# A change to a kernel

A Trainium2 kernel in raw Bass. Each change is traced through the code before it is run; then its result is given, and at the end why.

## The inputs

From the reference program:

~~~python
D_MODEL = 1024
BATCH = 1
SEQ = 256
DEPTH = 2
CHUNK = 64
Q_BLOCK = 128
HEAD_DIM = 64
D_MIX = D_MODEL
A_HEADS = 6
A_LEFT_CHUNKS = 8
A_REL_MAX = 128
A_NUM_REL = CHUNK + A_REL_MAX
B_HEADS = 5
IDX_HEADS = 8
IDX_DIM = 32
TOPK_MAX = 256
C_HEADS = 5
C_Q_RANK = 384
C_KV_RANK = 256
C_NOPE = 64
C_ROPE = 32
C_V = 64
D_FF = 2816
ROPE_THETA = 10000.0
EPS = 1e-6
NEG = -1e30
A_W = A_HEADS * HEAD_DIM
B_W = B_HEADS * HEAD_DIM
C_W = C_HEADS * C_V
IN_SIZES = (A_W, A_W, A_W, B_W, B_W, B_W, IDX_HEADS * IDX_DIM, IDX_DIM, IDX_HEADS,
            C_Q_RANK, C_KV_RANK, C_ROPE)
D_IN = 3 * A_W + 3 * B_W + IDX_HEADS * IDX_DIM + IDX_DIM + IDX_HEADS + C_Q_RANK + C_KV_RANK + C_ROPE
DEPTH_2 = 1
CTX_LEN = 256
GRID_W = 64
ML_WIDTH = D_MODEL // 2
ML_HEADS = 4
ML_HEAD_DIM = ML_WIDTH // ML_HEADS
ML_CHUNK = 128
GLA_WIDTH = D_MODEL - ML_WIDTH
GLA_HEADS = 4
GLA_DV = GLA_WIDTH // GLA_HEADS
GLA_KEY_WIDTH = GLA_WIDTH // 2
GLA_DK = GLA_KEY_WIDTH // GLA_HEADS
GLA_RANK = 16
def setup_inputs(seed=0):
    out = dict(first_inputs(seed))
    for name, value in second_inputs(seed + 1).items():
        if name != "x":
            out[name + "_2"] = value
    return out
def setup_inputs(seed=0):
    import zlib
    import numpy as np
    out = dict(_drawn_inputs(seed))
    spreads = {}
    factors = {'a_rel_bias': 3.405,
     'c_q_norm': 8.0,
     'c_kv_norm': 6.835,
     'ffn2_norm': 3.423,
     'b_mod_2': 2.813,
     'norm1_g_2': 7.836,
     'ml_norm_g_2': 64.0,
     'gla_alpha_b_2': 7.131,
     'gla_norm_g_2': 21.65,
     'norm2_g_2': 52.08,
     'norm_f_g_2': 8.463,
     'ml_conv_w_2': 6.406}
    for name, (base, spread) in spreads.items():
        noise = np.random.default_rng([zlib.crc32(name.encode()), seed]).standard_normal(out[name].shape)
        drawn = base * np.exp(spread * noise) if base else spread * noise
        out[name] = jnp.asarray(drawn.astype(out[name].dtype))
    for name, factor in factors.items():
        out[name] = (out[name] * factor).astype(out[name].dtype)
    return out
~~~

## The kernel

This version passes the check below. Parts that the changes do not touch are left out, as marked.

~~~python
import numpy as np
import concourse.bass as bass
from concourse import mybir
from contextlib import ExitStack
F32 = mybir.dt.float32
U32 = mybir.dt.uint32
F32R = mybir.dt.float32r
ALU = mybir.AluOpType
ACT = mybir.ActivationFunctionType
AX = mybir.AxisListType
NEG = -1e30
LOW = -3e38
# ... lines 13 to 18 left out
        self.sem, self.n, self.k = sem, 0, 0
    def up(self):
        self.n += 1
        return self.sem, 1
    def last(self):
        return self.sem, self.n
    def next(self):
        self.k += 1
        return self.sem, self.k
    def at(self, n):
        return self.sem, n
class Arrival(Signal):
    def up(self):
        self.n += 16
        return self.sem, 16
    def next(self):
        self.k += 16
        return self.sem, self.k
def shaped(v, shape):
    names = "abcd"[:len(shape)]
    if len(shape) > 1:
        v = v.rearrange("p (" + " ".join(names) + ") -> p " + " ".join(names),
                        **{k: s for k, s in zip(names[:-1], shape)})
    return v
class Region:
    def __init__(self, base, at, end):
        self.base, self.at, self.end = base, at, end
# ... lines 46 to 52 left out
        self.n, self.src, self.shape, self.slot, self.split = n, src, shape, slot, split
        self.stage, self.freed, self.after = stage, freed, after
def build(nc, A, out):
    ctx = ExitStack()
    with ctx:
        def sb(name, *shape, dt=F32):
            return ctx.enter_context(nc.sbuf_tensor(name, list(shape), dt))
# ... lines 60 to 63 left out
        BANK_PAIRS = [ctx.enter_context(nc.psum_tensor(f"PB{i}", [128, 1024], F32)) for i in range(4)]
        PB = [BANK_PAIRS[i // 2][:, i % 2 * 512:(i % 2 + 1) * 512] for i in range(8)]
        NS, SLOT, BIGN = 5, 2240, 18468
        with (nc.sbuf_tensor("RAW", [128, NS * SLOT], F32) as RAW, nc.sbuf_tensor("HTF", [128, 8192], F32) as HTF,
              nc.sbuf_tensor("BIG", [128, BIGN], F32) as BIG, nc.sbuf_tensor("HIF", [128, NS * SLOT], F32) as HIF):
# ... lines 69 to 102 left out
        out_done, bank_full, query_done = sig("out_done"), sig("bank_full"), sig("query_done")
        TILES, tenant = [], [None] * NX
        def plan(src, shape, freed, after, split=True, stage=None, slots=NS):
            some = range(NX if stage is not None else slots)
            i = min(some, key=lambda i: -1 if tenant[i] is None else tenant[i].n)
            t = Tile(len(TILES), src, shape, i, split, stage if i >= NS else None, freed, len(TILES) + after)
            t.before, tenant[i] = tenant[i], t
            size = int(np.prod(shape))
            assert size <= SLOT
            raw, high, low, a, c = MEM[i]
            t.raw, t.h, t.l = (shaped(m[:, x:x + size], shape) for m, x in ((raw, a), (high, c), (low, a)))
            t.visit = 1 if t.before is None else t.before.visit + 1
            t.splits = sum(u.split for u in TILES) + 1
            TILES.append(t)
            return t
# ... lines 118 to 120 left out
        def plan_ffn(i):
# ... lines 122 to 126 left out
            got = {"gate": [], "up": [], "down": [], "mod": {}}
            for j in range(11):
# ... lines 129 to 131 left out
                got["gate"].append(plan(wg[:, :, j * 256:(j + 1) * 256], (8, 256), gate_done.at(fs), 3 + m, stage=st))
                got["up"].append(plan(wu[:, :, j * 256:(j + 1) * 256], (8, 256), up_done.at(fs), 2 + m, stage=st))
                if m:
                    n = MODS[i][j - 3]
                    got["mod"][j] = plan(A["c_wmod"][n], (2, 1024), mod_read.at(MOD_READ[n]),
                                         2 if n < 8 else 1, split=False, stage=st)
                got["down"].append(plan(wd[:, 2 * j:2 * j + 2, :], (2, 1024), down_done.at(fs), 3, stage=st))
            return got
        def plan_out(w, base, slots=NS):
            wv = w.rearrange("(k p) n -> p k n", p=128)
            return [plan(wv[:, :, j * 256:(j + 1) * 256], (8, 256), out_done.at(base + j + 5), 1, slots=slots)
                    for j in range(4)]
        HYB_IN = (10, 9, 8, 7, 0, 1, 2, 3, 4, 6, 5)
        def plan_hybrid(l):
            wv = A["w_in"][l].rearrange("(k p) n -> p k n", p=128)
            wo = A["w_out"][l].rearrange("(f p) n -> p f n", p=128)
            got = {"in": []}
            for p, j in enumerate(HYB_IN):
                got["in"].append(plan(wv[:, :, j * 280:(j + 1) * 280], (8, 280), win_done.at(22 * l + 2 * p + 2),
                                      2 if p == 6 else 1))
                if p == 4:
                    got["uq"] = plan(A["c_w_uq"][l].rearrange("(k p) n -> p k n", p=128), (3, 480),
                                     wq_done.at(2 * l + 2), 2)
                if p == 5:
                    got["ukv"] = plan(A["c_w_ukv"][l].rearrange("(k p) n -> p k n", p=128), (2, 640),
                                      wkv_done.at(4 * l + 4), 2)
            got["out"] = [plan(wo[:, rows, :], (2, 1024), chunk_done.at(8 * l + 2 * x + 2), 1)
                          for x, rows in enumerate((slice(0, 2), slice(2, 7, 4), slice(5, 8, 2), slice(3, 5)))]
            return got
        CUTS = [0, 280] + [560 + 256 * i for i in range(13)]
        FILLED2 = (6, 9, 15, 17, 19, 21, 23, 25, 27, 35, 39, 41, 43, 45)
        def query_source(j):
            return A["c_wq"][j].rearrange("p (k n) -> p k n", k=8)
        def plan_second():
            wv = A["c_win"].rearrange("(k p) n -> p k n", p=128)
            got = {"in": []}
            for i in range(14):
# ... lines 169 to 176 stand in the diff
            FFN[2 * l] = plan_ffn(2 * l)
            HYB[l] = plan_hybrid(l)
            FFN[2 * l + 1] = plan_ffn(2 * l + 1)
        SECOND = plan_second()
        FAR_HIGH, FAR_LOW = [], []
        first_of = {i: FFN[i]["gate"][0].n for i in range(4)}
        hi = lo = 0
        for t in TILES:
# ... lines 185 to 191 left out
            while lo < min(t.n + 1 + ahead, hi):
                lo += 1
            assert lo > t.n
            FAR_HIGH.append(hi)
            FAR_LOW.append(lo)
# ... lines 197 to 199 left out
        def highs_upto(e, n):
            while made["high"] < n:
                u = TILES[made["high"]]
                made["high"] += 1
                if u.split:
                    e.wait_ge(slot_in[u.slot].sem, 16 * u.visit)
                    e.activation(u.h, u.raw, ACT.Copy).then_inc(*high_done.up())
        def lows(e, t):
            lows_upto(e, FAR_LOW[t.n])
        def lows_upto(e, n):
            while made["low"] < n:
                u = TILES[made["low"]]
                made["low"] += 1
                if u.split:
                    e.wait_ge(high_done.sem, u.splits)
                    e.tensor_tensor(u.l, u.raw, u.h.bitcast(F32), ALU.subtract).then_inc(*low_done.up())
        def high_piece(e, t, x):
            q = slice(4 * x, 4 * x + 4)
            made["high"] = t.n + 1
            if t.n or x:
                e.wait_ge(slot_in[t.slot].sem, 16 * t.visit)
            else:
                e.wait_ge(half_in.sem, 16)
            e.activation(t.h[:, q, :], t.raw[:, q, :], ACT.Copy).then_inc(*(high_done if x else first_high).up())
# ... lines 224 to 258 left out
        single_in = [arrival(f"single{i}_in") for i in range(4)]
        ident_in, cols_in, x_in = single_in[0], single_in[1], single_in[2:4]
        half_in = ctx_in
        rest_in = arrival("rest_in")
        ones_done = sig("ones_done")
        fn_in, fn_out = sig("fn_in"), sig("fn_out")
        def setup_sync(e, load):
# ... lines 266 to 272 left out
            e.dma_start(t.raw[:, 4:8, :], t.src[:, 4:8, :]).then_inc(*slot_in[t.slot].up())
            load(3)
            e.dma_start(CST[:, 128:768], A["c_cst"][:, 128:768]).then_inc(*rest_in.up())
            e.dma_start(FREE[96:98, 6:16, :], A["c_mask"]).then_inc(*rest_in.up())
# ... lines 277 to 302 left out
        def squares_pieces(e, pieces, hn):
            for b, lo, hi, arrived in pieces:
                e.wait_ge(*arrived)
                e.activation(hn[:, b, lo:hi], X[:, b, lo:hi], ACT.Square, scale=1.0 / 32,
                             accum_out=SQ[:, 2 * b + (lo > 0):2 * b + (lo > 0) + 1]).then_inc(*sq_done.up())
# ... lines 308 to 333 left out
        def normed_scalar(e, pieces, ready, x_before, hn, halves=0):
# ... lines 335 to 338 left out
            for j in range(4):
                q = slice(j * 256, (j + 1) * 256)
                e.activation(hn[:, 0, q], X[:, 0, q], ACT.Copy, scale=RSTD[:, 0:1]).then_inc(*hn_s.up())
# ... lines 342 to 347 left out
        def turn_tensor(e, src, banks, arrived=None, awake=0, upto=8):
# ... lines 349 to 368 left out
        def turn_scalar(e, gain, banks, arriving=None):
            turn_count["s"] += 1
            for kc in range(8):
                e.wait_ge(turned.sem, 8 * (turn_count["s"] - 1) + kc + 1)
                hd, _, ps = turned_views(kc, banks)
                e.activation(hd, ps, ACT.Copy, scale=1.0 if gain is None else gain(kc)).then_inc(*ht_high.up())
# ... lines 375 to 398 left out
        def turn_shifted_scalar(e, name):
            turn_count["s"] += 1
            for kc in range(8):
                e.wait_ge(*ht_shift.next())
                e.activation(HTH[:, kc, 0:256], HTF[:, 4096 + kc * 512:4096 + kc * 512 + 256],
                             ACT.Copy).then_inc(*ht_high.up())
# ... lines 405 to 543 left out
        def ffn_vector(e, i):
# ... lines 545 to 570 left out
            def modulation(t, n, w):
                if w == 0:
                    e.wait_ge(slot_in[t.slot].sem, 16 * t.visit)
# ... lines 574 to 819 left out
        def high_part(e, t, x):
            q = slice(t.src.shape[1] // 2 * x, t.src.shape[1] // 2 * (x + 1))
            assert made["high"] == t.n
            if x == 0:
                e.wait_ge(slot_in[t.slot].sem, 16 * t.visit)
# ... lines 825 to 836 left out
        def hybrid_tensor(e, l):
# ... lines 838 to 840 left out
            for what, *a in ORDER:
# ... lines 842 to 927 left out
                elif what == "score":
# ... lines 929 to 934 left out
                    if i == 1:
                        e.wait_ge(scored.sem, 2 * l + 2)
                        e.wait_ge(rest_in.sem, 32)
# ... lines 938 to 1143 left out
        def hybrid_scalar(e, l):
# ... lines 1145 to 1150 left out
            for what, *a in ORDER:
# ... lines 1152 to 1164 left out
                elif what == "index_turn":
                    highs(e, t["uq"])
                    e.wait_ge(index_turned.sem, 2 * l + 1)
                    e.activation(IQT.rearrange("p k n -> p (k n)"), PB[7][:, 0:512], ACT.Copy).then_inc(*iq_done.up())
                elif what == "uq":
                    highs(e, t["ukv"])
                elif what == "ukv":
                    for b in range(2):
                        for h in range(2):
                            e.wait_ge(*wkv_done.next())
                            e.activation(KV[:, b, h * 320:(h + 1) * 320], PB[KV_BANKS[b][h]][:, 0:320],
                                         ACT.Copy).then_inc(*kv_done.up())
# ... lines 1177 to 1197 left out
                elif what == "probs":
# ... lines 1199 to 1202 left out
                    e.activation(P_T[:, i % 2, :], turned_bank(i)[:, 0:384], ACT.Copy).then_inc(*att_copied.up())
                elif what == "sum":
# ... lines 1205 to 1208 left out
                    e.activation(OT[m % 6][0], PB[7][:, 0:256], ACT.Copy).then_inc(*ot_high.up())
# ... lines 1210 to 1213 left out
        def hybrid_gpsimd(e, l):
            e.wait_ge(rest_in.sem, 32)
# ... lines 1216 to 1246 left out
        reg.at = AT_A + 3084
# ... lines 1248 to 1278 left out
        CTXF = HTF[:, :].rearrange("p (i n) -> p i n", n=512)[:, :, 256:512]
# ... lines 1280 to 1292 left out
        def use(name, dst, width, bank, engine=None, parts=128, scale=1.0, heads=False):
# ... lines 1294 to 1317 left out
        for name, engine in (("VC2", "V"), ("VC3", "S"), ("VD2", "S"), ("VD3", "V"), ("VC0", "V"), ("VC1", "S"), ("VD0", "V")):
# ... lines 1319 to 1360 left out
        def evacuate(e, me, *names):
            for name in names:
# ... lines 1363 to 1366 left out
                elif engine == me:
# ... lines 1368 to 1373 left out
                    else:
                        e.activation(dst, src, ACT.Copy, scale=scale).then_inc(*bank_read_s.up())
# ... lines 1376 to 1841 left out
        def mixer_scalar(e):
# ... lines 1843 to 1860 left out
            def own_keys(n):
                for p in range(2):
# ... lines 1863 to 1865 left out
                    e.activation(PS1[:, 2 * p:2 * p + 2, :].rearrange("p h t -> p (h t)"), PB[4 + p][:, 0:258],
                                 ACT.Copy).then_inc(*intra_read.up())
# ... lines 1868 to 1980 left out
        def gla_tensor(e):
# ... lines 1982 to 2006 left out
            def own(b):
# ... lines 2008 to 2108 left out
        def gla_scalar(e):
            e.wait_ge(bank_read_v.sem, N_READ_V)
            e.activation(MO, MO, ACT.Sigmoid).then_inc(*gated.up())
            for d in (1, 0):
                e.wait_ge(copy_full.sem, 2 * (1 - d) + 1)
                e.activation(KST[d][:, 2:4, :].rearrange("p b t -> p (b t)"), PB[2 * d + 1][:, :],
                             ACT.Copy).then_inc(*copy_s.up())
            e.activation(TT.rearrange("p (b q n) -> p b q n", b=2, q=2), HMV, ACT.Square).then_inc(*squares.up())
            for d in (1, 0):
                e.wait_ge(add_full.sem, 2 - d)
                e.activation(SS[d][0].rearrange("p f t -> p (f t)"), PB[2 * d + 1][:, 0:256], ACT.Copy).then_inc(*carried.up())
# ... lines 2120 to 2145 left out
        def mix_turn_scalar(e):
            for kc in range(4):
                e.wait_ge(turned.sem, 8 * turn_count["s"] + kc + 1)
                hd, _, ps = turned_views(kc, TURN_MIX)
                e.activation(hd, ps, ACT.Copy, scale=mixed_gain(kc)).then_inc(*ht_high.up())
# ... lines 2151 to 2158 left out
        def mix_update(e, b, j):
            bank = mix_bank(b, j)
            xv = X[:, b, j * 256:(j + 1) * 256]
            e.wait_ge(*out_done.next())
# ... lines 2163 to 2232 left out
        def mix_out_tensor(e):
# ... lines 2234 to 2243 left out
            for j in range(4):
                if j < 3:
                    tile_ready(e, SECOND["out"][j])
# ... lines 2247 to 2255 left out
            for j in range(4):
                if j == 0:
# ... lines 2258 to 2260 left out
                    x.then_inc(*out_done.up())
                    gla_turn(1)
                else:
                    if j == 3:
                        tile_ready(e, SECOND["out"][j])
                    part(0, j, 4, 8).then_inc(*out_done.up())
# ... lines 2267 to 2269 left out
        def mix_second(e, j):
            mm3(e, mix_bank(1, j), turned_halves(slice(128, 256)),
                weight_halves(SECOND["out"][j], slice(0, 256))).then_inc(*out_done.up())
        keys_in = arrival("keys_in")
        query_read, score_full, score_read = sig("query_read"), sig("score_full"), sig("score_read")
        late_in = arrival("late_in")
        h2_s, h2_v = sig("h2_s"), sig("h2_v")
        index_done = sig("index_done")
# ... lines 2278 to 2282 left out
        P_HN, QP = reg(2, 1024), reg(2, 2, 256)
        H2 = [BANK_PAIRS[2 * b + 1][:, :] for b in range(2)]
        KEYT, SC, WQ2 = reg(16, 128), reg(8, 2, 128), reg(2048)
        own = Region(BIG, 0, 1024)
        WK, CD, OH = own(2, 256), own(2, 16, 16), reg(4, 16, 16)
        FIRST_WORK, FIRST_PAIRS = CTXF[:, 4, :], CTXF[:, 5, :].rearrange("p (a b) -> p a b", a=16)
        FIRST_SUMS = CTXF[:, 6, 0:64]
        IO16 = reg(16)
        TS, TIF, TI = (reg(2, 2, 16) for _ in range(3))
        BS = reg(2, 8, 16)
        BI, I1, I1F, ID = reg(2, 16), reg(2, 2, 16), reg(4, 16), reg(4, 16)
        IDX = reg(2, 128).bitcast(U32)
        GW, AV = reg(2, 8, 16), reg(2, 128)
        HN = [CTXF[:, 0:4, :], P_HN[:, 1, :].rearrange("p (i n) -> p i n", i=4)]
        LAST_IDX = I1[:, 0, 0, 0:4].bitcast(U32)
        HT_WHOLE = P_HN.rearrange("p b (k t) -> p k b t", t=128)
        SQUARES = QP.rearrange("p a x n -> p (a x n)")
        FNG = P_HN[:, 0, :]
        FNG_ROW = KEYT[0:1, 0:8, :].rearrange("p k t -> p (k t)")
# ... lines 2302 to 2318 stand in the diff
        row_in = [arrival(f"row{i}_in") for i in range(NG)]
        GATHERS = [(p, j) for p in range(8) for j in range(32)]
        BATCHES = [(g,) for g in range(4)] + [(g, g + 1) for g in range(4, 252, 2)] + [(g,) for g in range(252, 256)]
# ... lines 2322 to 2324 left out
        QUERY_READ_AT = {g + 1: u for g, (u, c) in QUERY_AT.items() if c}
        SCORE_AT = {g + 2: u for g, (u, c) in QUERY_AT.items() if c}
        SCORE_READ_AT = {g + 3: u for g, (u, c) in QUERY_AT.items() if c}
# ... lines 2328 to 2331 left out
        for g in range(256):
            if g in QUERY_AT and QUERY_AT[g][1]:
                u = QUERY_AT[g][0]
                if u > 7 and UNITS[u][0] in PLACE_BEHIND:
                    freed += [(i, ("query", u + 1)) for i in PLACE_BEHIND[UNITS[u][0]]]
            freed.append((freed[g][0], ("mix", g + 1)))
        for i, before in freed[:258]:
# ... lines 2339 to 2341 left out
        LAST_Y = PLACES[PLACE_OF[255]][:, 0:512]
        SUM_AT = [127 + 6, 255]
        PIECES = [("norm", 0, 0, 0)] + [("alone", 1, n, 2 + n // 4) for n in range(0, 23, 4)]
# ... lines 2345 to 2351 stand in the diff
        def peer_tensor(e):
            for kc in range(8):
                if kc % 2 == 0:
                    e.wait_ge(*(hn_v if kc % 4 else hn_s).next())
                x = e.transpose(PB[4 + kc // 2][:, kc % 2 * 128:(kc % 2 + 1) * 128], hn_of(0, kc), IDENT)
                if kc % 2:
# ... lines 2358 to 2384 stand in the diff
                for g in range(2):
                    for i in range(4):
                        k = 4 * g + i
                        x = e.transpose(PB[4 * b + 2 + g][:, i * 128:(i + 1) * 128], P_HN[:, b, k * 128:(k + 1) * 128], IDENT)
# ... lines 2389 to 2399 stand in the diff
            mix_second(e, 1)
            mix_second(e, 2)
            mix_second(e, 3)
            e.wait_ge(x_done.sem, X_MIX + 6)
            turned_back(0)
# ... lines 2405 to 2411 stand in the diff
                    x = e.transpose(PB[4 + 2 * (kc // 4)][:, kc % 4 * 128:(kc % 4 + 1) * 128], hn_of(1, kc), IDENT)
                    if kc % 4 == 3:
# ... lines 2414 to 2416 left out
            for g, (p, j) in enumerate(GATHERS):
# ... lines 2418 to 2421 left out
                if g in QUERY_AT:
                    if QUERY_AT[g] == (8, 0):
                        e.wait_ge(h2_s.sem, 12)
                    query(*QUERY_AT[g])
# ... lines 2426 to 2432 stand in the diff
                    for h in range(2):
                        x = e.matmul(PB[4 + h][:, :], ONES[0:1, :], FNG_ROW[:, h * 512:(h + 1) * 512], start=True, stop=True)
# ... lines 2435 to 2439 left out
                if g in LAST_V:
                    v = LAST_V[g]
                    e.wait_ge(row_in[PLACE_OF[v]].sem, 16 * VISIT[v])
                    for h in ((1, 0) if g == 254 else (0,)):
                        x = e.matmul(PB[4 + h][:, :], DIAG[:, g % 4, :], PLACES[PLACE_OF[v]][:, 1024 + h * 512:1536 + h * 512],
# ... lines 2445 to 2448 left out
                for h in range(2):
                    x = e.matmul(PB[4 * b + h][:, :], DIAG[:, g % 4, :], PLACES[PLACE_OF[g]][:, 1024 + h * 512:1536 + h * 512],
# ... lines 2451 to 2454 left out
        def score_bank_of(u):
            return PB[6 + u % 2]
# ... lines 2457 to 2470 left out
        def peer_vector(e):
            for i in (0, 2):
                e.wait_ge(turned.sem, TURNED + i + 1)
                for kc in (2 * i, 2 * i + 1):
                    e.tensor_scalar(HT_WHOLE[:, kc, 0, :], PB[4 + i][:, kc % 2 * 128:(kc % 2 + 1) * 128], GA[:, 4, kc:kc + 1],
                                    GA[:, 5, kc:kc + 1], ALU.mult, ALU.add).then_inc(*h2_v.up())
            lane = [None, None]
            state = {"piece": 0}
            def top16(n, vals, idx, src, work):
                idx = idx.bitcast(U32)
                if n == 0:
                    return e.max(vals[:, 0:8], src)
                if n == 1:
                    return e.max_index(idx[:, 0:8], vals[:, 0:8], src)
# ... lines 2485 to 2488 left out
                return e.max_index(idx[:, 8:16], vals[:, 8:16], work)
# ... lines 2490 to 2496 left out
            def selection_alone(b, h, n):
                i = h % 2
                rows_ = [128, 2, 16, 16]
                own = slice(2 * i, 2 * i + 2)
# ... lines 2501 to 2510 left out
                if n == 19:
                    return e.tensor_tensor(OH[:, own, :, :], I1F[:, own, :].unsqueeze(3).broadcast_to(rows_),
                                           IO16.unsqueeze(1).unsqueeze(1).broadcast_to(rows_), ALU.is_equal)
                if n == 20:
                    return e.tensor_tensor(OH[:, own, :, :], OH[:, own, :, :],
                                           TIF[:, :, i, :].unsqueeze(2).broadcast_to(rows_), ALU.mult)
                if n == 21:
                    return e.tensor_reduce(ID[:, own, :], OH[:, own, :, :], AX.X, ALU.add)
                return e.scalar_tensor_tensor(IDX[:, b, h * 16:(h + 1) * 16], ID[:, 2 * i, :], 128.0, ID[:, 2 * i + 1, :],
                                              ALU.mult, ALU.add)
            def selection_both(b, h, n):
                rows_ = [128, 4, 16, 16]
                if n == 10:
                    return e.tensor_copy(TIF, TI.bitcast(U32))
# ... lines 2525 to 2527 left out
                if n == 17:
                    e.tensor_scalar(I1[:, 0, :, :].bitcast(U32), BI.bitcast(U32), 4, None, ALU.logical_shift_right)
                    return e.tensor_scalar(I1[:, 1, :, :].bitcast(U32), BI.bitcast(U32), 15, None, ALU.bitwise_and)
                if n == 18:
                    return e.tensor_copy(I1F, I1.rearrange("p x h k -> p (x h) k").bitcast(U32))
# ... lines 2533 to 2535 left out
                if n == 20:
                    return e.tensor_tensor(OH, OH, TIF.rearrange("p x h k -> p (x h) k").unsqueeze(2).broadcast_to(rows_),
# ... lines 2538 to 2540 left out
                return e.scalar_tensor_tensor(IDX[:, b, h * 16:(h + 2) * 16], ID[:, 0:2, :].rearrange("p h k -> p (h k)"),
# ... lines 2542 to 2545 left out
            def gates(p, which):
                b, own = p // 4, heads_of(p, which)
                n = own.stop - own.start
                e.wait_ge(*v_step.last())
                e.tensor_tensor(GW[:, b, own, :], BS[:, b, own, :], BS[:, b, own, 0:1].broadcast_to([128, n, 16]),
                                ALU.subtract).then_inc(*fn_in.up())
            def piece():
                kind, p, first, _ = PIECES[state["piece"]]
# ... lines 2554 to 2558 left out
                if kind == "norm":
                    own = heads_of(p, first)
                    n = own.stop - own.start
                    gw = GW[:, b, own, :]
# ... lines 2563 to 2566 left out
                    e.wait_ge(*v_step.last())
                    e.tensor_tensor(gw, gw, SM[:, 8:8 + n].unsqueeze(2).broadcast_to([128, n, 16]),
                                    ALU.mult).then_inc(*gates_ready.up())
# ... lines 2570 to 2576 stand in the diff
                        x.then_inc(*(index_done if n == 22 else v_step).up())
# ... lines 2578 to 2584 stand in the diff
                            if lane[i] is not None:
                                e.wait_ge(*lane[i])
                            selection_each(b, h + i, n).then_inc(*v_step.up())
                            lane[i] = v_step.last()
                    else:
                        e.wait_ge(*lane[1])
                        selection_both(b, h, n).then_inc(*(index_done if n == 22 and p < 7 else v_step).up())
                        lane[0] = lane[1] = v_step.last()
                        if n == 22 and p == 7:
                            e.wait_ge(*v_step.last())
                            e.tensor_scalar(LAST_IDX[:, 0:2], IDX[:, 1, 126:128], 1, None, ALU.logical_shift_left).then_inc(*v_step.up())
                            e.wait_ge(*v_step.last())
                            e.tensor_scalar(LAST_IDX[:, 2:4], LAST_IDX[:, 0:2], 1, None, ALU.bitwise_or).then_inc(*index_done.up())
# ... lines 2598 to 2602 left out
            def block_sum(b):
                if b:
# ... lines 2605 to 2608 left out
                    e.scalar_tensor_tensor(PB[5][:, :], PLACES[PLACE_OF[v]][:, 1536:2048], AV[:, 1, 127:128], PB[5][:, :],
# ... lines 2610 to 2634 left out
            def in_turn(x):
                x.then_inc(*v_step.up())
                e.wait_ge(*v_step.last())
            def decoded(lo, n, places, shift, mask):
                rows_ = [128, 2, n, places]
                own, bi = slice(lo, lo + n), BI[:, 0, lo:lo + n].bitcast(U32)
                oh = OH[:, 0:2, lo:lo + n, 0:places]
                e.tensor_scalar(I1[:, 0, 0, own].bitcast(U32), bi, shift, None, ALU.logical_shift_right)
                in_turn(e.tensor_scalar(I1[:, 1, 0, own].bitcast(U32), bi, mask, None, ALU.bitwise_and))
                in_turn(e.tensor_copy(I1F[:, 0:2, own], I1[:, :, 0, own].bitcast(U32)))
                in_turn(e.tensor_tensor(oh, I1F[:, 0:2, own].unsqueeze(3).broadcast_to(rows_),
# ... lines 2646 to 2651 stand in the diff
            src = [SC[:, 0, x, :] for x in range(2)]
# ... lines 2653 to 2664 stand in the diff
            in_turn(e.max(BS[:, 0, 0, lo], sums))
            in_turn(e.max_index(BI[:, 0, lo].bitcast(U32), BS[:, 0, 0, lo], sums))
            decoded(0, 8, 8, 3, 7)
            mix_update(e, 1, 1)
            e.match_replace(work[0], ts[0][:, lo], src[0], LOW)
            in_turn(e.match_replace(work[1], ts[1][:, lo], src[1], LOW))
            e.max(ts[0][:, hi], work[0])
            in_turn(e.max(ts[1][:, hi], work[1]))
            e.max_index(ti[0][:, hi], ts[0][:, hi], work[0])
            in_turn(e.max_index(ti[1][:, hi], ts[1][:, hi], work[1]))
            e.tensor_copy(TIF[:, :, 0, hi], TI[:, :, 0, hi].bitcast(U32))
            in_turn(e.tensor_tensor(FIRST_PAIRS, ts[0].unsqueeze(2).broadcast_to([128, 16, 16]),
                                    ts[1].unsqueeze(1).broadcast_to([128, 16, 16]), ALU.add))
            in_turn(e.match_replace(FIRST_WORK, BS[:, 0, 0, lo], FIRST_PAIRS.rearrange("p a b -> p (a b)"), LOW))
            in_turn(e.max(BS[:, 0, 0, hi], FIRST_WORK))
            in_turn(e.max_index(BI[:, 0, hi].bitcast(U32), BS[:, 0, 0, hi], FIRST_WORK))
# ... lines 2681 to 2684 left out
            for g, (p, j) in enumerate(GATHERS):
# ... lines 2686 to 2689 left out
                u = PLACES[PLACE_OF[g]][:, 0:1024]
# ... lines 2691 to 2700 left out
                while state["piece"] < len(PIECES) and PIECES[state["piece"]][3] <= g:
                    piece()
        def peer_scalar(e):
            def squares_of(b, lo, hi, n):
                e.wait_ge(x_done.sem, X_MIX + n)
                e.activation(HN[b][:, lo // 256:hi // 256, :], X[:, b, lo:hi].rearrange("p (i n) -> p i n", n=256), ACT.Square,
                             scale=1.0 / 32, accum_out=SQ[:, 2 * b + (lo > 0):2 * b + (lo > 0) + 1]).then_inc(*sq_done.up())
            def shifted(b, kc, bank, at):
                e.activation(HT_WHOLE[:, kc, b, :], PB[bank][:, at * 128:(at + 1) * 128], ACT.Identity, scale=GA[:, 4, kc:kc + 1],
# ... lines 2710 to 2724 stand in the diff
                gw = GW[:, p // 4, h:h + 2, :] if which == 2 else GW[:, 0, which:which + 1, :]
                e.wait_ge(*fn_in.next())
                e.activation(gw, gw, ACT.Exp).then_inc(*fn_out.up())
# ... lines 2728 to 2732 left out
            for i in (0, 2):
                e.activation(HN[0][:, i, :], X[:, 0, i * 256:(i + 1) * 256], ACT.Copy,
# ... lines 2735 to 2742 left out
            def second_norm(g):
# ... lines 2744 to 2747 left out
                if g == NORMED_AT:
                    sqrt_scalar(e, RSTD[:, 1:2])
                    e.wait_ge(*rs_done.last())
                    for i in range(4):
                        e.activation(HN[1][:, i, :], X[:, 1, i * 256:(i + 1) * 256], ACT.Copy,
# ... lines 2753 to 2758 left out
            softs = {at: (p, which) for kind, p, which, at in PIECES if kind == "gates"}
            for batch in BATCHES:
# ... lines 2761 to 2767 left out
                for x in range(c, c + n):
                    y = e.activation(AV[:, b, x:x + 1], AV[:, b, x:x + 1], ACT.Copy, scale=gw_flat[:, b, x:x + 1])
                y.then_inc(*s_step.up())
                e.wait_ge(*s_step.last())
                for x, g in enumerate(batch):
                    if g > 3:
                        e.wait_ge(row_mixed.sem, g - 3)
                    e.activation(DIAG[:, g % 4, :], IDENT, ACT.Copy, scale=AV[:, b, c + x:c + x + 1]).then_inc(*diagonal.up())
# ... lines 2776 to 2778 left out
                for g in batch:
# ... lines 2780 to 2786 left out
                    if g == GAIN_AT:
                        e.wait_ge(copy_full.sem, 7)
                        e.activation(FNG, BANK_PAIRS[2][:, :], ACT.Copy).then_inc(*copy_s.up())
                    for b in range(2):
                        if g == SUM_AT[b]:
# ... lines 2792 to 2797 left out
                            sqrt_scalar(e, SM[:, 16 + 2 * b:17 + 2 * b])
                            if b:
                                e.wait_ge(*rs_done.last())
# ... lines 2801 to 2815 stand in the diff
                    half = slice(0, 1024) if g < 256 else slice(1024, 2048)
                    e.indirect_dma_start(out=PLACES[PLACE_OF[g]][:, half], out_offset=None,
                                         in_=A["c_experts"].rearrange("n (t w) -> (n t) w", t=2),
# ... lines 2819 to 2822 left out
                e.indirect_dma_start(out=PLACES[PLACE_OF[g]], out_offset=None, in_=A["c_experts"],
                                     in_offset=bass.IndirectOffsetOnAxis(ap=IDX[:, p // 4, c:c + 1], axis=0)
                                     ).then_inc(*row_in[PLACE_OF[g]].up())
        def sync(e):
            loaded = 1
            def load(upto):
                nonlocal loaded
                while loaded < upto:
                    t = TILES[loaded]
                    loaded += 1
                    if t.before is not None:
                        e.wait_ge(*t.before.freed)
                    if t.stage:
                        e.wait_ge(x_done.sem, X_AFTER[f"ffn{t.stage}"] - 4)
                    e.dma_start(t.raw, t.src).then_inc(*slot_in[t.slot].up())
            setup_sync(e, load)
            load(FFN[0]["gate"][3].n)
            crow_sync(e, 2)
            for l in range(2):
                load(HYB[l]["in"][4].n)
                e.wait_ge(x_done.sem, X_AFTER[f"hyb{l}"] - 4)
                e.dma_start(WB, A["c_relw"][l]).then_inc(*bias_in.up())
                load(FFN[2 * l + 1]["up"][1].n)
                if l == 0:
                    load(FFN[1]["down"][1].n)
                    e.wait_ge(x_done.sem, X_AFTER["hyb0"])
                    crow_sync(e, 2)
            load(FFN[3]["down"][1].n)
# ... lines 2851 to 2853 left out
            load(SECOND["in"][0].n)
            e.wait_ge(mod_stored.sem, 2)
            e.dma_start(FG, A["final_norm"].partition_broadcast(128)).then_inc(*gain_in.up())
            load(SECOND["in"][3].n)
# ... lines 2858 to 2868 left out
            load(SECOND["in"][13].n)
# ... lines 2870 to 2874 left out
            load(SECOND["wq"][0].n)
            e.wait_ge(mixer_in.sem, 160)
            e.wait_ge(inter_full.sem, 8)
            e.wait_ge(pair_full.sem, 4)
# ... lines 2879 to 2898 stand in the diff
                if i == 3:
                    e.wait_ge(copy_s.sem, 4)
                else:
# ... lines 2902 to 2998 left out
def tensors(nc, inputs):
# ... lines 3000 to 3008 left out
    own = [(1024, 1256), (2048, 2064), (3600, 3632), (1256, 1536), (512, 1024), (2064, 2576), (0, 512), (3088, 3344),
           (2576, 3088), (1536, 2048), (3344, 3600)]
    arrays["in_c_win"] = np.ascontiguousarray(np.concatenate([w[:, a:b] for a, b in own], axis=1))
    wq = np.asarray(inputs["peer_wq_2"])[0].reshape(8, 128, 8, 256)
# ... lines 3013 to 3033 left out
~~~

## The check

Each version is built for the chip and then run in the instruction-level simulator with its race detector on. The run must end, and the outputs must be finite and agree with the reference within bounds. A version can fail by a data race, a semaphore race, a deadlock, NaN or inf, wrong values, a read of memory that it has not written, or a refusal by the build. The simulator fills memory that was never written with NaN and refuses most reads of bytes that still belong to an earlier tile. The race detector takes semaphore waits and drains, with what follows from them, as order. Queue order serves between TensorE's matmuls and transposes, except in the row-tile case below; on another engine it does not order a compute instruction's write after an earlier compute instruction's read, whatever the distance. It also counts as data races, when nothing orders them, two engines on one PSUM bank and 32-partition quadrant, reads included; two matmuls from different row tiles of one tiling mode into one bank and quadrant; and two Pool instructions in which different Q7 cores both read or both write the same 16 partitions, the cores being counted from each operand's start partition. A wait on an engine's compute instruction covers its earlier compute instructions. Most reads of SBUF or PSUM bytes last written under another tensor's name are refused, padding included.

## Change 1, to the kernel above

~~~diff
--- before.py
+++ after.py
@@ -169,8 +169,8 @@
                 got["in"].append(plan(wv[:, :, CUTS[i]:CUTS[i + 1]], (8, CUTS[i + 1] - CUTS[i]),
                                       bank_full.at(FILLED2[i]), 1, slots=NS - 1))
             got["out"] = plan_out(A["w_out_2"][0], 0, NS - 1)
-            got["wq"] = [plan(query_source(j), (8, 256), query_done.at(j + 3), 1, split=False, slots=NS if j == 0 else NS - 1)
-                         for j in (0, 4, 7)]
+            got["wq"] = [plan(query_source(j), (8, 256), query_done.at(j + 4), 1, split=False, slots=NS if j == 2 else NS - 1)
+                         for j in (2, 6)]
             return got
         FFN, HYB = [None] * 4, [None] * 2
         for l in range(2):
@@ -2302,17 +2302,19 @@
         DIAG = reg(4, 128)
         ROW_A, ROW_B = reg(2048), reg(2048)
         SLOTS = [[m[:, i * SLOT:i * SLOT + 2048] for m in (RAW, HIF)] for i in [t.slot for t in SECOND["out"]] + [4]]
-        assert [t.slot for t in SECOND["wq"]] == [4] + [t.slot for t in SECOND["out"][0:2]]
-        PLACES = [SLOTS[1][1], ROW_B] + SLOTS[2] + SLOTS[3] + [HTF[:, i:i + 2048] for i in (0, 2048)]
+        assert [t.slot for t in SECOND["wq"]] == [4, SECOND["out"][0].slot]
+        PLACES = [ROW_B] + SLOTS[1] + SLOTS[2] + SLOTS[3]
         EARLY = len(PLACES)
-        HOMES = {0: SLOTS[4][0], 1: SLOTS[4][1], 2: WQ2, 3: ROW_A, 4: SLOTS[0][0], 5: SLOTS[0][1], 7: SLOTS[1][0]}
-        WQ = {j: shaped(m, (8, 256)) for j, m in HOMES.items()}
-        WQ[6] = CTXF[:, 8:16, :]
-        WQ_IN = {1: single_in[0], 2: single_in[1], 3: single_in[2], 5: single_in[3], 6: late_in}
-        WQ_TILES = (0, 4, 7)
-        PLACE_BEHIND = {}
-        for j in (0, 1, 3, 4, 5, 6, 7):
-            behind = [HTF[:, i:i + 2048] for i in (4096, 6144)] if j == 6 else [HOMES[j]]
+        HOMES = {2: SLOTS[4][0], 3: SLOTS[4][1], 4: WQ2, 5: ROW_A, 6: SLOTS[0][0], 7: SLOTS[0][1]}
+        WQ = {j: m.rearrange("p (k c n) -> p k c n", c=2, n=128) for j, m in HOMES.items()}
+        WQ[0] = CTXF[:, 8:16, :].rearrange("p k (c n) -> p k c n", c=2)
+        WQ[1] = HTF[:, :].rearrange("p (k c n) -> p k c n", c=2, n=512)[:, :, :, 0:128]
+        WQ_IN = {0: late_in, 1: single_in[0], 3: single_in[1], 4: single_in[2], 5: single_in[3], 7: rest_in}
+        WQ_AT = {0: 16, 1: 32, 3: 32, 4: 32, 5: 32, 7: 48}
+        WQ_TILES = (2, 6)
+        PLACE_BEHIND = {0: []}
+        for j in (1, 2, 3, 5, 6, 7):
+            behind = [HTF[:, i:i + 2048] for i in range(0, 8192, 2048)] if j == 1 else [HOMES[j]]
             PLACE_BEHIND[j] = [len(PLACES) + i for i in range(len(behind))]
             PLACES += behind
         NG = len(PLACES)
@@ -2345,7 +2347,7 @@
         PIECES += [("gates", 0, 1, 8), ("norm", 0, 1, 10)]
         for p in range(1, 8):
             at = {1: 15, 3: 60}.get(p, 32 * p - 24)
-            PIECES += [("choice", p, n, at + n // (4 if p == 1 else 2)) for n in range(0, 24, 4)]
+            PIECES += [("choice", p, n, at + n // 2) for n in range(0, 24, 4)]
             PIECES += [("gates", p, 2, at + 13), ("norm", p, 2, at + 16)]
         def hn_of(b, kc):
             return HN[b][:, kc // 2, kc % 2 * 128:(kc % 2 + 1) * 128]
@@ -2358,27 +2360,31 @@
                     x.then_inc(*turned.up())
             def scores(u):
                 j, b = UNITS[u]
-                e.wait_ge(query_read.sem, u + 1)
+                if u:
+                    e.wait_ge(query_read.sem, u + 2)
                 if u > 1:
-                    e.wait_ge(score_read.sem, u - 1)
+                    e.wait_ge(score_read.sem, u)
                 for x in range(2):
+                    if u == 0:
+                        e.wait_ge(query_read.sem, x + 1)
                     y = e.matmul(score_bank_of(u)[:, x * 128:(x + 1) * 128], QP[:, u % 2, x, 0:128], KEYT[:, 2 * j + x, :],
                                  start=True, stop=True)
-                y.then_inc(*score_full.up())
+                    if x or u == 0:
+                        y.then_inc(*score_full.up())
             def weights_of(j):
                 if j in WQ_TILES:
                     t = SECOND["wq"][WQ_TILES.index(j)]
                     e.wait_ge(slot_in[t.slot].sem, 16 * t.visit)
                 else:
-                    e.wait_ge(WQ_IN[j].sem, 16 if j == 6 else 32)
+                    e.wait_ge(WQ_IN[j].sem, WQ_AT[j])
                 return WQ[j]
             def query(u, c):
                 j, b = UNITS[u]
                 if c == 0 and u > 1:
-                    e.wait_ge(query_read.sem, u - 1)
-                w, q = weights_of(j), slice(c * 128, (c + 1) * 128)
+                    e.wait_ge(query_read.sem, u)
+                w = weights_of(j)
                 for k in range(8):
-                    x = e.matmul(PB[4 + u % 2][:, c * 128:(c + 1) * 128], w[:, k, q], HT_WHOLE[:, k, b, :], start=k == 0, stop=k == 7)
+                    x = e.matmul(PB[4 + u % 2][:, c * 128:(c + 1) * 128], w[:, k, c, :], HT_WHOLE[:, k, b, :], start=k == 0, stop=k == 7)
                 if c:
                     x.then_inc(*query_done.up())
             def turned_back(b):
@@ -2389,11 +2395,12 @@
                 x.then_inc(*copy_full.up())
             w = weights_of(0)
             e.wait_ge(x_done.sem, X_MIX + 2)
-            for k in range(8):
-                e.wait_ge(*(h2_s if k % 4 > 1 else h2_v).next())
-                for c in range(2):
-                    x = e.matmul(PB[c][:, 0:128], w[:, k, c * 128:(c + 1) * 128], HT_WHOLE[:, k, 0, :], start=k == 0, stop=k == 7)
-            x.then_inc(*query_done.up())
+            for c in range(2):
+                for k in range(8):
+                    if c == 0:
+                        e.wait_ge(*(h2_s if k % 4 > 1 else h2_v).next())
+                    x = e.matmul(PB[c][:, 0:128], w[:, k, c, :], HT_WHOLE[:, k, 0, :], start=k == 0, stop=k == 7)
+                x.then_inc(*query_done.up())
             e.wait_ge(keys_in.sem, 32)
             scores(0)
             e.wait_ge(x_done.sem, X_MIX + 4)
@@ -2405,7 +2412,7 @@
             query(1, 0)
             query(1, 1)
             def turn_second():
-                e.wait_ge(score_read.sem, 8)
+                e.wait_ge(score_read.sem, 9)
                 for kc in range(8):
                     if kc % 2 == 0:
                         e.wait_ge(*hn_s.next())
@@ -2426,7 +2433,7 @@
                 if g in SCORE_AT:
                     scores(SCORE_AT[g])
                 if g == H2_AT:
-                    e.wait_ge(score_read.sem, 16)
+                    e.wait_ge(score_read.sem, 17)
                     turned_back(1)
                 if g == GAIN_AT:
                     e.wait_ge(gain_in.sem, 32)
@@ -2570,7 +2577,7 @@
                     return
                 if kind == "alone":
                     if first == 0:
-                        e.wait_ge(score_read.sem, 2)
+                        e.wait_ge(score_read.sem, 3)
                     for n in range(first, min(first + 4, 23)):
                         e.wait_ge(*v_step.last())
                         x = selection_each(0, 1, n) if n in EACH else selection_alone(0, 1, n)
@@ -2578,7 +2585,7 @@
                     return
                 if first == 0:
                     lane[0] = lane[1] = None
-                    e.wait_ge(score_read.sem, 8 * b + h + 2)
+                    e.wait_ge(score_read.sem, 8 * b + h + 3)
                 for n in range(first, min(first + 4, 23)):
                     if n in EACH:
                         for i in range(2):
@@ -2646,6 +2653,7 @@
                                         IO16[:, 0:places].unsqueeze(1).unsqueeze(1).broadcast_to(rows_), ALU.is_equal))
                 in_turn(e.tensor_tensor(oh, oh, TIF[:, :, 0, 0:places].unsqueeze(2).broadcast_to(rows_), ALU.mult))
                 in_turn(e.tensor_reduce(ID[:, 0:2, own], oh, AX.X, ALU.add))
+                own = slice(max(lo, 1), lo + n)
                 e.scalar_tensor_tensor(IDX[:, 0, own], ID[:, 0, own], 128.0, ID[:, 1, own], ALU.mult,
                                        ALU.add).then_inc(*index_done.up())
             lo, hi = slice(0, 8), slice(8, 16)
@@ -2653,12 +2661,15 @@
             ts, ti = ([m[:, x, 0, :] for x in range(2)] for m in (TS, TI.bitcast(U32)))
             work = [FIRST_WORK[:, x * 128:(x + 1) * 128] for x in range(2)]
             e.wait_ge(score_read.sem, 1)
+            in_turn(e.max(ts[0][:, lo], src[0]))
+            e.max_index(ti[0][:, lo], ts[0][:, lo], src[0])
+            e.wait_ge(score_read.sem, 2)
+            in_turn(e.max(ts[1][:, lo], src[1]))
+            in_turn(e.max_index(ti[1][:, lo], ts[1][:, lo], src[1]))
+            in_turn(e.tensor_copy(TIF[:, :, 0, lo], TI[:, :, 0, lo].bitcast(U32)))
+            e.scalar_tensor_tensor(IDX[:, 0, 0:1], TIF[:, 0, 0, 0:1], 128.0, TIF[:, 1, 0, 0:1], ALU.mult,
+                                   ALU.add).then_inc(*index_done.up())
             e.wait_ge(keys_in.sem, 32)
-            e.max(ts[0][:, lo], src[0])
-            in_turn(e.max(ts[1][:, lo], src[1]))
-            e.max_index(ti[0][:, lo], ts[0][:, lo], src[0])
-            in_turn(e.max_index(ti[1][:, lo], ts[1][:, lo], src[1]))
-            e.tensor_copy(TIF[:, :, 0, lo], TI[:, :, 0, lo].bitcast(U32))
             sums = FIRST_SUMS
             in_turn(e.tensor_tensor(sums.rearrange("p (a b) -> p a b", a=8), ts[0][:, lo].unsqueeze(2).broadcast_to([128, 8, 8]),
                                     ts[1][:, lo].unsqueeze(1).broadcast_to([128, 8, 8]), ALU.add))
@@ -2710,15 +2721,26 @@
                              bias=GA[:, 5, kc:kc + 1]).then_inc(*h2_s.up())
             def score(u):
                 j, b = UNITS[u]
+                if u == 0:
+                    for x in range(2):
+                        e.wait_ge(*score_full.next())
+                        e.activation(SC[:, 0, x, :], score_bank_of(0)[:, x * 128:(x + 1) * 128],
+                                     ACT.Copy).then_inc(*score_read.up())
+                    return
                 e.wait_ge(*score_full.next())
                 if b:
-                    e.wait_ge(index_done.sem, 3 + j // 2)
+                    e.wait_ge(index_done.sem, 4 + j // 2)
                 e.activation(SC[:, j, :, :], shaped(score_bank_of(u)[:, 0:256], (2, 128)), ACT.Copy).then_inc(*score_read.up())
             def query_copy(u):
-                e.wait_ge(query_done.sem, u + 1)
+                if u == 0:
+                    for c in range(2):
+                        e.wait_ge(query_done.sem, c + 1)
+                        e.activation(QP[:, 0, c, 0:128], PB[c][:, 0:128], ACT.Copy).then_inc(*query_read.up())
+                    return
+                e.wait_ge(query_done.sem, u + 2)
                 if u > 1:
-                    e.wait_ge(score_full.sem, u - 1)
-                src = shaped(PB[4 + u % 2][:, 0:256], (2, 128)) if u else shaped(BANK_PAIRS[0][:, :], (2, 512))[:, :, 0:128]
+                    e.wait_ge(score_full.sem, u)
+                src = shaped(PB[4 + u % 2][:, 0:256], (2, 128))
                 e.activation(QP[:, u % 2, :, 0:128], src, ACT.Copy).then_inc(*query_read.up())
             def exponentials(p, which):
                 h = 2 * (p % 4)
@@ -2801,15 +2823,15 @@
                                 e.activation(X[:, 1, 512:1024], LAST_Y, ACT.Copy, scale=SM[:, 18:19]).then_inc(*copy_s.up())
         def peer_gpsimd(e):
             for g, (p, j) in enumerate(GATHERS + [(7, 32), (7, 33)]):
-                if g in (0, 7, 16):
-                    e.wait_ge(index_done.sem, (0, 7, 16).index(g) + 1)
+                if g in (0, 1, 8, 16):
+                    e.wait_ge(index_done.sem, (0, 1, 8, 16).index(g) + 1)
                 elif j == 0:
-                    e.wait_ge(index_done.sem, p + 3)
-                if g in (0, 2, 4):
+                    e.wait_ge(index_done.sem, p + 4)
+                if g in (1, 3, 5):
                     e.wait_ge(out_done.sem, 6 + g // 2)
                 kind, n = USED_BY[g]
                 if kind == "query":
-                    e.wait_ge(query_done.sem, n)
+                    e.wait_ge(query_done.sem, n + 1)
                 elif kind == "mix":
                     e.wait_ge(row_mixed.sem, n)
                 if g > 253:
@@ -2879,20 +2901,21 @@
             for s, g in enumerate((G1, G2)):
                 e.dma_start(g, MOD_ROWS[s].partition_broadcast(128)).then_inc(*mixer_in.up())
             def load_query(j):
-                e.dma_start(WQ[j], query_source(j)).then_inc(*WQ_IN[j].up())
-            load_query(6)
+                e.dma_start(WQ[j], query_source(j).rearrange("p k (c n) -> p k c n", c=2)).then_inc(*WQ_IN[j].up())
+            load_query(0)
             e.wait_ge(carry_read.sem, 8)
             load(SECOND["wq"][0].n + 1)
-            load_query(1)
+            load_query(3)
             e.dma_start(KEYT, A["c_keys"].rearrange("p (h k) -> p h k", h=16)).then_inc(*keys_in.up())
-            load_query(2)
+            load_query(4)
             e.wait_ge(heads_turned.sem, HEADS_BEFORE + 2)
             e.dma_start(IO16, A["c_cst2"][:, 2048:2064]).then_inc(*keys_in.up())
-            load_query(3)
+            load_query(5)
+            e.wait_ge(out_done.sem, 4)
+            load_query(1)
             load(SECOND["wq"][1].n + 1)
-            load_query(5)
-            load(SECOND["wq"][2].n + 1)
-            e.wait_ge(score_full.sem, 16)
+            load_query(7)
+            e.wait_ge(score_full.sem, 17)
             e.dma_start(FNG_ROW, A["norm_f_g_2"]).then_inc(*gain_in.up())
             for i in range(4):
                 b, q = i // 2, slice(i % 2 * 512, (i % 2 + 1) * 512)
~~~

### Trace

1. The hunks, in order.
- `plan_second`: the `wq` tiles go from three (0, 4, 7) to two (2, 6).
- `PLACES`, `HOMES`, `WQ`, `WQ_IN`, `WQ_AT`: weight 0 moves to CTXF blocks 8:16. Weight 1 moves to the first 128 columns of each 512-column HTF block. `rest_in` is reused for weight 7.
- `PIECES`: the step for p == 1.
- `scores`, `query`: counts shift by one; `weights_of` takes its count from `WQ_AT`. Unit 0 is signalled per half on `score_full`, `query_read` and `query_done`, touching PB[0], PB[1] and PB[6].
- First query: the loops over c and k are swapped.
- `turn_second`, `H2_AT` and the piece waits: `score_read` plus one.
- `decoded` and the vector start: index 0 is decided early, giving one more `index_done`.
- `score`, `query_copy`: two copies each for unit 0.
- `peer_gpsimd`: new gather waits. `sync`: new load order.

2. Do the tiles and the assert agree? SECOND's other tiles use `slots=NS - 1`, so slot 4 has the oldest tenant and tile 2 takes it. The next choice among slots 0..3 is the oldest of the four `out` tiles, which is `out[0]`. That gives `[4, SECOND["out"][0].slot]`, as asserted. The lines that compute FAR_HIGH are left out.

3. Shapes: each `HOMES` entry is 2048 = 8·2·128. WQ[0] is 8 blocks of 256 split in two. WQ[1] is HTF as 8·2·512 with `0:128` kept, i.e. 16 runs of 128, or 2048 elements. The source `p k (c n) -> p k c n` has the same count. `w[:, k, c, :]` is [128, 128], the same operand as before. All legal.

4. Does the WQ[1] load overwrite live data? CTXF takes columns 256:512 of each block, so HN[0], FIRST_WORK and WQ[0] are disjoint from it. The lower 256 columns hold turned values for 256 tokens, and WQ[1] covers tokens 0:128. `e.wait_ge(out_done.sem, 4)` comes before `load_query(1)`. `mix_out_tensor` increments `out_done` once for each `part(0, j, ...)`, so 4 ends block 0, and `mix_second` uses `slice(128, 256)`. Closed, as far as the printed lines show.

5. Weight semaphores: single_in[0..3] each had one earlier load, so 32 is the second arrival. `late_in` gives 16. `rest_in` has two printed setup increments, 32, and weight 7 makes 48. Its older waits at 32 belong to the hybrid layers, well ahead of this load. The HIF half of slot 4 gets weight 3 after `carry_read` 8, as weight 1 did. Weight 7 goes to `SLOTS[0][1]` after `load(SECOND["wq"][1].n + 1)`, whose tile waits for `out_done` 5.

6. Places: the early list is 1 + 2 + 2 + 2 = 7. Behind weights come 4 for j = 1 and five singles, so NG = 16, as before (8 + 8). Gathers: g = 0 uses ROW_B, 1 and 2 use SLOTS[1], 3 and 4 SLOTS[2], 5 and 6 SLOTS[3]. The waits at g = 1, 3, 5 are `6 + g // 2` = 6, 7, 8, matching the release of out tiles 1, 2, 3. The HTF places open only after the second-block use of weight 1. The printed `QUERY_AT[g] == (8, 0)` starts that block, and weight 0 should be read by then; UNITS itself is left out.

7. Index order: index 0 gives `index_done` 1, `decoded(0, 8)` 2, `decoded` of the upper half 3, "alone" 4, and p = 1 gives 5. The gathers wait 1, 2, 3, 4 at g = 0, 1, 8, 16 and `p + 4` later; `score` waits `4 + j // 2`. The first decode now writes 1:8 through `slice(max(lo, 1), lo + n)`, leaving index 0 alone. The best pair is (0, 0), so `TIF[:, 0, 0, 0:1] * 128 + TIF[:, 1, 0, 0:1]` is the right value. The added max, max_index and copy are each followed by an `in_turn` before their reader; `ti[0]` is covered by the wait after `max(ts[1])`.

8. Query counts: unit 0 increments `query_done`, `query_read`, `score_full` and `score_read` twice each, unit u reaches u + 2. For u = 1, `scores` waits `query_read` 3. For u = 2, `score_read` 2 releases both halves of unit 0's bank. For u = 15 it needs `score_read` 15, which unit 13 gives. `query_copy(2)` waits `score_full` 2, both reads of QP half 0. The piece waits `8 * b + h + 3` are unit h+1's count. No deadlock appears.

9. The first query's halves: the c = 0 group goes into PB[0] and increments `query_done` to 1. The scalar copy then reads `PB[0][:, 0:128]` while the c = 1 matmuls write PB[1]. These are different banks, so the overlap is clean.

10. Do the score halves have the same separation? `score_bank_of(u)` is `return PB[6 + u % 2]`, so for u = 0 both halves are in PB[6]. TensorE: x = 0 waits `query_read` 1, writes `PB[6][:, 0:128]` and increments `score_full` to 1. x = 1 waits only `query_read` 2, then writes `PB[6][:, 128:256]`. ScalarE in `score(0)`: the first `score_full.next()` is 1, then it reads `score_bank_of(0)[:, 0:128]` and increments `score_read` to 1.

11. Is the x = 0 read ordered against the x = 1 matmul? From Tensor to Scalar the wait is for value 1, which the x = 0 matmul alone supplies. From Scalar to Tensor, `query_read` 2 comes from the second QP copy, not from the score read, and `if u > 1` skips any `score_read` wait. Neither direction holds. Both touch all 128 partitions of PB[6], hence the same quadrants. The Trainium skill's PSUM page states that a TensorE write and a ScalarE read in one bank and quadrant collide even at disjoint columns. The old code read only after the single increment of the x = 1 matmul.

12. Could another wait on Scalar cover it? The lines calling `score(0)` are left out. Nothing printed in `score` or `query_copy` waits for a later Tensor signal. Splitting the signal lets this read begin before the second half, so the printed dependency leaves the pair unordered.

13. Weighing: layouts, counts, gathers and index splitting close. The PB[6] overlap between the x = 1 score matmul and ScalarE's copy of the first half stays open, and a detector that counts bank and quadrant should report it. No build refusal or deadlock was found before it. The forecast is a data race.

Verdict before the run: it fails with a data race (chance of passing: 6 in 100).

### Result

The version failed with a data race.

~~~text
PsumBankConflict: PSUM bank conflict (core 0): PE WRITE(PB3) and the earlier Activation READ(PB3) both use PSUM bank 6, partitions 0-31, and nothing orders them: the earlier instruction is Activation instruction #732 and engine PE is only synchronized with Activation instructions through #731.
Prior Instruction I-16463 : ACT Activation wait:S[score_full]>=1 out=[dt.float32@BIG_set+7168:[[18468, 128], [1, 128]]] in=[dt.float32@PB3_set:[[1024, 128], [1, 128]], 0, 1, 0] func=ActivationFunctionType.Copy  update:S[score_read]++1
Current Instruction I-9799 :  PE Matmult wait:S[query_read]>=2 out=[dt.float32@PB3_set+128:[[1024, 128], [1, 128]]] in=[dt.float32@BIG_set+5248:[[18468, 128], [1, 128]], dt.float32@BIG_set+4352:[[18468, 128], [1, 128]]] start_tensor_calc=True stop_tensor_calc=True tile_size=(128, 128) tile_position=(0, 0)  update:S[score_full]++1
~~~

## Trying a fix

Steps 10 and 11 found this fault. PB3 holds bank 6: the Matmult waiting for query_read 2 is the x = 1 half of scores(0), and Activation #732 is the copy that score_full 1 admits. A repair can make that matmul wait for score_read 1, which keeps the early first half.

~~~diff
--- before.py
+++ after.py
@@ -2368,4 +2368,6 @@
                     if u == 0:
                         e.wait_ge(query_read.sem, x + 1)
+                        if x:
+                            e.wait_ge(score_read.sem, 1)
                     y = e.matmul(score_bank_of(u)[:, x * 128:(x + 1) * 128], QP[:, u % 2, x, 0:128], KEYT[:, 2 * j + x, :],
                                  start=True, stop=True)
~~~

The second half is written only after the first copy has left bank 6, and the second copy already waits for score_full 2, so bank 6 alternates cleanly. A cycle is unlikely: the message puts that copy at #732, directly after #731, which query_read 2 covers, and it needs only score_full 1. No count changes. The remaining risk is a second race hidden behind this one, such as the gather of row 0 into ROW_B or weight 1 in HTF. Chance of passing: 77 in 100.

The patched version passed the check.

The run confirms that the wait for `score_read` 1 orders the second half behind the first copy, without a deadlock; nothing was run on a chip. The patch cures the fault and keeps the early first half. It gives up the overlap of the x = 1 matmul with that copy, which a bank of its own for that half would keep. The hidden race that the forecast feared did not show.

## Why change 1 failed

The deciding rule is in the check's text and the Trainium skill's PSUM page: two engines in one bank and 32-partition quadrant collide, even at disjoint columns. Before the change, one `score_full` increment after both halves put the read behind both matmuls. A chip is exposed too: the page records error 1004 and wrong data for colliding reads. That is not run here.

The trace in hindsight. The forecast was right. Steps 10 and 11 decided it. Step 12 is too wide: "Nothing printed in `score` or `query_copy` waits for a later Tensor signal". In fact `score(0)` takes `score_full` 2 for its second half, and `query_copy(2)` waits for `score_full` 2; the first of these comes only after the first read, and neither orders that read. Step 8 names the wrong unit for the second block: `8 * b + h + 3` is the count of unit 8·b + h + 1, which is unit h + 1 only for b = 0. This does not touch the verdict. Steps 2, 4, 5, 6 and 12 leaned partly on left-out lines. The patched version keeps the new layouts, load order, places, counts and early index, so the simulator settles the doubts of steps 2 to 9 as far as this check goes.

To carry over. When one completion signal over two PSUM writes is split so that another engine can read the first half early, check that the halves lie in different banks or quadrants, or that a wait orders the read against the second write; disjoint columns are not enough.
